# A change to a kernel

A Trainium2 kernel in raw Bass. Each change is traced through the code before it is run; then its result is given, and at the end why.

## The inputs

From the reference program:

~~~python
D_MODEL = 1024
BATCH = 1
SEQ = 256
DEPTH = 2
D_MIX = D_MODEL
D_MLSTM = D_MIX // 2
D_SB = D_MIX - D_MLSTM
H_MLSTM = 4
DH_MLSTM = D_MLSTM // H_MLSTM
H_SB = 8
DH_SB = D_SB // H_SB
CONV_K = 4
MLSTM_CHUNK = 64
SB_BLOCK = 128
P_IN = 4 * D_MLSTM + 2 * H_MLSTM + 3 * D_SB
D_FF_DENSE = 2752
N_EXPERTS = 8
TOP_K = 2
D_FF_EXPERT = 3584
N_DENSE_LAYERS = (DEPTH + 1) // 2
N_MOE_LAYERS = DEPTH // 2
EPS = 1e-6
M_INIT = -1e30
kernel_name = 'hybrid_mlstm_stickbreak_moe'
_drawn_inputs = setup_inputs
def setup_inputs(seed: int = 0) -> dict:
    key = jax.random.key(seed)
    ks = jax.random.split(key, 20)
    f32 = jnp.float32
    nrm = lambda k, shape, fan_in: jax.random.normal(k, shape, f32) * (fan_in ** -0.5)
    return {
        'x': jax.random.normal(ks[0], (BATCH, SEQ, D_MODEL), f32),
        'norm_mix_g': 1.0 + 0.02 * jax.random.normal(ks[1], (DEPTH, D_MODEL), f32),
        'w_in': nrm(ks[2], (DEPTH, D_MODEL, P_IN), D_MODEL),
        'b_igate': 0.1 * jax.random.normal(ks[3], (DEPTH, H_MLSTM), f32),
        'b_fgate': 3.0 + 3.0 * jax.random.uniform(ks[4], (DEPTH, H_MLSTM), f32),
        'conv_w': nrm(ks[5], (DEPTH, CONV_K, 2 * D_MLSTM), CONV_K),
        'conv_b': 0.02 * jax.random.normal(ks[6], (DEPTH, 2 * D_MLSTM), f32),
        'g_mlstm': 1.0 + 0.02 * jax.random.normal(ks[7], (DEPTH, D_MLSTM), f32),
        'g_sb': 1.0 + 0.02 * jax.random.normal(ks[8], (DEPTH, D_SB), f32),
        'w_out': nrm(ks[9], (DEPTH, D_MIX, D_MODEL), D_MIX),
        'norm_ffn_g': 1.0 + 0.02 * jax.random.normal(ks[10], (DEPTH, D_MODEL), f32),
        'ffn_w_gate': nrm(ks[11], (N_DENSE_LAYERS, D_MODEL, D_FF_DENSE), D_MODEL),
        'ffn_w_up': nrm(ks[12], (N_DENSE_LAYERS, D_MODEL, D_FF_DENSE), D_MODEL),
        'ffn_w_down': nrm(ks[13], (N_DENSE_LAYERS, D_FF_DENSE, D_MODEL), D_FF_DENSE),
        'w_router': nrm(ks[14], (N_MOE_LAYERS, D_MODEL, N_EXPERTS), D_MODEL),
        'moe_w_gate': nrm(ks[15], (N_MOE_LAYERS, N_EXPERTS, D_MODEL, D_FF_EXPERT), D_MODEL),
        'moe_w_up': nrm(ks[16], (N_MOE_LAYERS, N_EXPERTS, D_MODEL, D_FF_EXPERT), D_MODEL),
        'moe_w_down': nrm(ks[17], (N_MOE_LAYERS, N_EXPERTS, D_FF_EXPERT, D_MODEL), D_FF_EXPERT),
        'norm_final_g': 1.0 + 0.02 * jax.random.normal(ks[18], (D_MODEL,), f32),
    }
def setup_inputs(seed=0):
    import zlib
    import numpy as np
    out = dict(_drawn_inputs(seed))
    spreads = {}
    factors = {'b_igate': 38.205,
     'conv_b': 3.439,
     'g_mlstm': 2.902,
     'norm_final_g': 8.381,
     'g_sb': 3.972,
     'norm_ffn_g': 3.289}
    for name, (base, spread) in spreads.items():
        noise = np.random.default_rng([zlib.crc32(name.encode()), seed]).standard_normal(out[name].shape)
        drawn = base * np.exp(spread * noise) if base else spread * noise
        out[name] = __import__('jax').numpy.asarray(drawn.astype(out[name].dtype))
    for name, factor in factors.items():
        out[name] = (out[name] * factor).astype(out[name].dtype)
    return out
~~~

## The kernel

This version passes the check below. Parts that the changes do not touch are left out, as marked.

~~~python
from contextlib import ExitStack
import concourse.bass as bass
from concourse import mybir
F32 = mybir.dt.float32
F32R = mybir.dt.float32r
BF16 = mybir.dt.bfloat16
I32 = mybir.dt.int32
U32 = mybir.dt.uint32
ALU = mybir.AluOpType
ACT = mybir.ActivationFunctionType
AX = mybir.AxisListType
P = 128
TT = 2
D = 1024
KC = D // P
DEPTH = 2
HM, DHM = 4, 128
HS, DHS = 8, 64
CONV_K = 4
DM = HM * DHM
GATES = 4 * DM
SBC = GATES + 2 * HM
FG = HM * KC
F_DENSE = 2752
F_EXPERT = 3584
E = 8
FB = 512
NEG = -1e30
EPS = 1e-6
NRAW = 6
NSPLIT = 3
PIECE = 2048
QS, KS, VS, QM, KM, VM, OM = range(7)
BLOCKS = 7
FIRST_COLUMN = [SBC, SBC + 512, SBC + 1024, 0, DM, 2 * DM, 3 * DM]
OUT_PIECES = (2, 3, 0, 1)
MIX_PIECES = 2 * BLOCKS + 4
DENSE_FULL = F_DENSE // FB
TAIL = F_DENSE - DENSE_FULL * FB
FFN_PIECES = 6 * DENSE_FULL + 3
EB = F_EXPERT // FB
# ... lines 42 to 46 left out
HEAD_BANK = (4, 5, 0, 1)
# ... lines 48 to 62 left out
def trunk(nc, x, w_in, b_igate, b_fgate, conv_w, conv_b, g_mlstm, g_sb, w_out,
# ... lines 64 to 68 left out
    with ExitStack() as ctx:
        def sb(name, shape, dt=F32):
            return ctx.enter_context(nc.sbuf_tensor(name, shape, dt))
        def sem(name):
            return ctx.enter_context(nc.semaphore(name))
        raw = sb("raw", [P, NRAW, PIECE])
        whi = sb("whi", [P, NSPLIT, PIECE], F32R)
        wlo = sb("wlo", [P, NSPLIT, PIECE], F32R)
# ... lines 77 to 79 left out
        xT_hi = sb("xT_hi", [P, KC, TT * P], F32R)
        xT_lo = sb("xT_lo", [P, KC, TT * P], F32R)
# ... lines 82 to 96 left out
        rb = sb("rb", [P, TT * P])
# ... lines 98 to 108 left out
        iota_i = sb("iota_i", [P, P], I32)
        iota = sb("iota", [P, P])
        iota_e = sb("iota_e", [P, E])
        top_i = sb("top_i", [P, TT, 8], U32)
# ... lines 113 to 120 stand in the diff
        ssq = sb("ssq", [P, 4])
        ssq_eps = sb("ssq_eps", [P, 2])
        rms = sb("rms", [P, 2])
        rstd = sb("rstd", [P, 2])
        acol = sb("acol", [P, TT, HM])
        emcol = sb("emcol", [P, TT, HM])
        den = sb("den", [P, TT, HM])
# ... lines 128 to 139 left out
        ps = ctx.enter_context(nc.psum_tensor("ps", [P, 8, 512], F32))
# ... lines 141 to 155 left out
        rows = [y[0:HM, r // 2, 256 * (r % 2):256 * (r % 2) + 256] for r in range(4)]
# ... lines 157 to 164 left out
        def turned(s, half, c):
            bank = (0 if (s, half) == (ROUTE_SEAM, 1) else 2) + c // 2
# ... lines 167 to 175 left out
        arrived = [sem(f"arrived{i}") for i in range(NRAW)]
        hi_ready = sem("hi_ready")
        lo_ready = sem("lo_ready")
        piece_used = sem("piece_used")
        x_in = [sem("x_in0"), sem("x_in1")]
        small_in = sem("small_in")
# ... lines 182 to 192 stand in the diff
        hT_hi_ready = sem("hT_hi_ready")
        hT_ready = sem("hT_ready")
        diag_ready = sem("diag_ready")
# ... lines 196 to 209 left out
        wif_hi_ready = sem("wif_hi_ready")
# ... lines 211 to 304 left out
        MIX_SEAM, FFN_SEAM, ROUTE_SEAM = (0, 2), 1, 3
# ... lines 306 to 308 left out
        def _(sp):
            loop = Loop()
            def load(i, parts):
                if loop.reg is not None or i >= NRAW:
                    sp.wait_ge(lo_ready, loop.at("piece", i - NRAW + 1))
                for place, src in parts:
                    sp.dma_start(place, src).then_inc(arrived[i % NRAW], 16)
            def cols(i, w, half, c0, n=FB):
                v = raw[:, i % NRAW, :].rearrange("p (k n) -> p k n", k=4)
                rows_ = w[half * 512:(half + 1) * 512, bass.ds(c0, n)]
                load(i, [(v, rows_.rearrange("(k p) n -> p k n", p=P))])
            def two_rows(i, w, r0):
                v = raw[:, i % NRAW, :].rearrange("p (k n) -> p k n", k=2)
                load(i, [(v, w[bass.ds(r0, 256), :].rearrange("(k p) n -> p k n", p=P))])
            def mixer(l):
# ... lines 324 to 330 stand in the diff
                                sp.dma_start(h[:, t, :], x[0, t * P:(t + 1) * P, :]
                                             ).then_inc(x_in[t], 16)
                for i in range(4):
                    two_rows(n + 2 * BLOCKS + i, w_out[l], 256 * OUT_PIECES[i])
            def first_columns(g, k0, k1):
# ... lines 336 to 354 stand in the diff
            for half in range(2):
                cols(n + half, wg, half, 0)
            for half in range(2):
                cols(n + 2 + half, wu, half, 0)
            with sp.Fori(0, DENSE_FULL - 1) as r:
# ... lines 360 to 368 left out
            c0 = DENSE_FULL * FB
# ... lines 370 to 381 left out
            def job(e, next_rows=False):
# ... lines 383 to 385 left out
                for f in range(EB):
# ... lines 387 to 393 left out
                    if f == 3 and next_rows:
                        sp.wait_ge(x_sent, 16 * 2 * TT)
                        sp.wait_ge(xg_ps, loop.at("half", 2))
# ... lines 397 to 406 left out
            sp.wait_ge(table_ready, 1)
# ... lines 408 to 591 left out
        def _(act):
# ... lines 593 to 595 left out
            def own(ins):
                steps[0] += 1
                ins.then_inc(act_step, 1)
                act.wait_ge(act_step, steps[0])
# ... lines 600 to 605 left out
            def split_upto(i):
                while done[0] <= i:
                    split(done[0])
                    done[0] += 1
# ... lines 610 to 633 left out
            def hT_copy(s, half, to, upto=KC):
                act.wait_ge(hT_ps, 4 * (s - 1) + 2 * half + TT)
                for c in range(min(4, upto - 4 * half)):
                    k = 4 * half + c
                    if s == FFN_SEAM and k == 2 * OUT_PIECES[3]:
                        act.wait_ge(piece_used, MIX_BASE[0] + MIX_PIECES)
                    act.activation(to[:, k, :], turned(s, half, c), ACT.Copy,
                                   scale=gT[:, s, k:k + 1]).then_inc(hT_hi_ready, 1)
            def rb_copy(s):
                act.wait_ge(rb_ps, s // 2 + 1)
                act.activation(rb[:], ps[:, 5, 0:256], ACT.Copy).then_inc(rb_ready, 1)
# ... lines 645 to 659 left out
            def mixer(l):
                n, q, s = MIX_BASE[l], 2 * l, MIX_SEAM[l]
                if l == 0:
                    def xT_high(k0, k1):
                        for k in range(k0, k1):
                            act.activation(xT_hi[:, k, :], xT_f[:, k, :], ACT.Copy,
                                           scale=gT[:, s, k:k + 1]).then_inc(hT_hi_ready, 1)
                    def high_part(i, c0, c1, ready):
                        act.activation(whi[:, i, c0:c1], raw[:, i, c0:c1], ACT.Copy).then_inc(ready, 1)
# ... lines 669 to 692 stand in the diff
                    root(s, 0)
                    square(s, 3)
                    root(s, 1)
                    act.wait_ge(consts, CONSTS)
                else:
                    seam(s)
                split_upto(n + 2)
                def evacuate(b):
                    act.wait_ge(piece_used, n + 2 * b + 2)
                    bank = ps[:, 2 * (b % 2):2 * (b % 2) + 2, :]
# ... lines 703 to 724 left out
                def gate_columns():
                    act.wait_ge(gcol_ps, l + 1)
                    v = ps[:, 6, 64:80].rearrange("p (m t h) -> p m t h", m=2, t=TT)
                    act.activation(acol[:], v[:, 0], ACT.Copy).then_inc(gcol, 1)
# ... lines 729 to 820 left out
            act.dma_start(wif[:].rearrange("p l c -> p (l c)"), w_gates).then_inc(wif_in, 16)
# ... lines 822 to 828 left out
            def gate_silu(f, last_piece, width=512):
                act.wait_ge(piece_used, last_piece)
# ... lines 831 to 837 left out
            def hid_high_dense(f, width=512):
                for t in range(TT):
                    act.wait_ge(dense_hidT, loop.at("half", TT * f + t + 1))
                    act.activation(hid_hi[:, f % 2, 512 * t:512 * t + width], ps[:, 2 + t, 0:width],
                                   ACT.Copy).then_inc(hid_hi_ready, 1)
# ... lines 843 to 847 left out
            for f in range(1, DENSE_FULL):
                for i in range(6):
                    split_upto(n + 4 + 6 * (f - 1) + i + 3)
                    if i == 0:
                        hid_high_dense(f - 1)
# ... lines 853 to 862 stand in the diff
                if i == 2:
                    hid_high_dense(DENSE_FULL, 2 * P)
            mixer(1)
# ... lines 866 to 880 left out
            def gathered(o):
                for half in range(2):
                    act.wait_ge(xg_ps, loop.at("half", 2 * o + half + 1))
                    act.activation(xT_hi[:, 4 * half:4 * half + 4, 0:P],
                                   ps[:, 2 + half, :].rearrange("p (c t) -> p c t", t=P),
                                   ACT.Copy).then_inc(xg_hi_ready, 1)
            def scatter_matrix():
                act.wait_ge(scatT_ps, loop.at("job", 2 - E))
                act.activation(scatT[:], ps[:, 6, 0:256].rearrange("p (t c) -> p t c", t=TT),
                               ACT.Copy).then_inc(scatT_ready, 1)
            def e_silu(i, f):
                act.wait_ge(piece_used, loop.at("piece", n + i + 1))
                act.activation(silu[:, 0:512], ps[:, 2 * (f % 2), :], ACT.Silu).then_inc(e_sil, 1)
            def hid_high(f):
                act.wait_ge(e_hidT, loop.at("block", f + 1))
                if f >= 2:
                    act.wait_ge(piece_used, loop.at("piece", n + down_piece(f - 2, 1, EB) + 1))
                act.activation(hid_hi[:, f % 2, 0:512], ps[:, 4 + f % 2, :], ACT.Copy
                               ).then_inc(e_hid_hi, 1)
            def rest_of_job(then_next):
                for i in range(4, JOB_PIECES + (4 if then_next else 0)):
# ... lines 902 to 914 left out
                    if i == JOB_PIECES - 1:
                        for c in range(2):
                            if c == 0:
                                act.wait_ge(o_sum, loop.at("job", 1))
                            else:
                                act.wait_ge(piece_used, loop.at("piece", n + JOB_PIECES))
# ... lines 921 to 973 left out
        def _(dve):
            loop = Loop()
            done = [0]
            steps = [0]
            def own(ins):
                steps[0] += 1
                ins.then_inc(dve_step, 1)
                dve.wait_ge(dve_step, steps[0])
# ... lines 982 to 986 left out
            def split(i):
                dve.wait_ge(hi_ready, loop.at("piece", i + 1))
                dve.tensor_tensor(wlo[:, i % NSPLIT, :], raw[:, i % NRAW, :],
                                  whi[:, i % NSPLIT, :].bitcast(F32), ALU.subtract).then_inc(lo_ready, 1)
            def split_upto(i):
                while done[0] <= i:
                    split(done[0])
                    done[0] += 1
# ... lines 995 to 1012 left out
                for t in range(TT):
                    dve.tensor_scalar(diag[:, t, :], ident[:], rstd[:, t:t + 1], None, ALU.mult
                                      ).then_inc(diag_ready, 1)
# ... lines 1016 to 1023 stand in the diff
            def seam(s, used, first_piece):
                add_rows(used, s)
                split_upto(first_piece + 1)
# ... lines 1027 to 1040 left out
            def mixer(l):
                n, q, s = MIX_BASE[l], 2 * l, MIX_SEAM[l]
                if l:
                    dve.wait_ge(hid_ready, TT * (DENSE_FULL + 1))
                dve.memset(qkp[:, :, 0:3], 0.0).then_inc(dve_step, 1)
                steps[0] += 1
                if l == 0:
                    def xT_low(k0, k1):
                        for k in range(k0, k1):
                            dve.wait_ge(hT_hi_ready, k + 1)
                            dve.scalar_tensor_tensor(xT_lo[:, k, :], xT_f[:, k, :], gT[:, s, k:k + 1],
                                                     xT_hi[:, k, :].bitcast(F32), ALU.mult,
                                                     ALU.subtract).then_inc(hT_ready, 1)
                    def low_part(i, c0, c1, ready):
                        dve.tensor_tensor(wlo[:, i, c0:c1], raw[:, i, c0:c1],
# ... lines 1056 to 1080 stand in the diff
                    dve.wait_ge(consts, CONSTS)
                else:
                    seam(s, n, n)
                def evacuate(b):
                    dve.wait_ge(piece_used, n + 2 * b + 2)
                    dve.wait_ge(rb_ready, l + 1)
                    bank = ps[:, 2 * (b % 2):2 * (b % 2) + 2, :].rearrange(
# ... lines 1088 to 1091 left out
                    else:
                        g = b - QM
                        to = ksT[:] if b == KS else qkp[:, 4 * g:4 * g + 4, 3:259]
                        ins = dve.tensor_tensor(to, bank, token_scale(4), ALU.mult)
                    ins.then_inc(cols_out, 1)
                def convolve(g, part):
                    dve.wait_ge(cols_out, 4 * l + g + 3)
                    for tap in range(CONV_K):
                        for j in range(2):
# ... lines 1101 to 1107 left out
                            else:
                                dve.wait_ge(dve_step, steps[0] - 1)
                                ins = dve.scalar_tensor_tensor(qkc[:, c, :], src, w, qkc[:, c, :],
                                                               ALU.mult, ALU.add)
                            if (tap, j) == (CONV_K - 1, 1):
                                dve.wait_ge(dve_step, steps[0])
                                ins.then_inc(conv_done, 1)
                            else:
                                ins.then_inc(dve_step, 1)
                                steps[0] += 1
# ... lines 1118 to 1129 stand in the diff
                    own(dve.scalar_tensor_tensor(rows[5], rows[1], 0.0, rows[4],
                                                 ALU.min, ALU.subtract))
                    own(dve.tensor_tensor_scan(rows[2], ones[0:HM, 0:1].to_broadcast([HM, 256]), rows[5], 0.0,
                                               ALU.mult, ALU.add))
                    own(dve.tensor_tensor(rows[6], rows[0], rows[2], ALU.subtract))
                    own(dve.tensor_tensor_scan(rows[3], rows[6], rows[6], NEG,
# ... lines 1136 to 1146 left out
                def soft(p):
# ... lines 1148 to 1151 left out
                    dve.scalar_tensor_tensor(softp[:], ps[:, 4:6, 0:384], 0.0, zt[:], ALU.max,
                                             ALU.add).then_inc(softp_ready, 1)
# ... lines 1154 to 1236 left out
            def add_row(used, s, m):
                if m < 3:
                    dve.wait_ge(sums_out, 3 * (s - 1) + m + 1)
                else:
                    dve.wait_ge(piece_used, used)
                c, t = m // TT, m % TT
                part = h[:, t, 512 * c:512 * c + 512]
                dve.tensor_tensor(part, part, ps[:, 4 + 2 * t + c, :], ALU.add).then_inc(h_ready, 1)
# ... lines 1245 to 1251 left out
            def hidden(f):
                dve.wait_ge(piece_used, loop.at("piece", FFN_BASE + gate_piece(f, 1) + 3))
# ... lines 1254 to 1258 left out
            def hid_low_dense(f, width=512):
                for t in range(TT):
                    dve.wait_ge(hid_hi_ready, loop.at("half", TT * f + t + 1))
                    v = slice(512 * t, 512 * t + width)
                    dve.tensor_tensor(hid_lo[:, f % 2, v], ps[:, 2 + t, 0:width],
                                      hid_hi[:, f % 2, v].bitcast(F32), ALU.subtract
                                      ).then_inc(hid_ready, 1)
            def tail_hidden():
                for t in range(TT):
                    dve.memset(prod[:, 512 * t + P:512 * t + TAIL], 0.0).then_inc(tail_zeros, 1)
                for t in range(TT):
                    dve.wait_ge(sil_ready, TT * DENSE_FULL + t + 1)
# ... lines 1271 to 1280 left out
            with dve.Fori(0, (DENSE_FULL - 1) // 2) as r:
                loop.reg, loop.per = r, {"piece": 12, "half": 2 * TT}
                for f in (1, 2):
                    for i in range(6):
                        split(n + 4 + 6 * (f - 1) + i + 3)
                        if i == 0:
                            hid_low_dense(f - 1)
                        if i == 3:
                            hidden(f)
# ... lines 1290 to 1299 stand in the diff
            hid_low_dense(DENSE_FULL, 2 * P)
            mixer(1)
            s = ROUTE_SEAM
            def split_half(i, part):
                if part == 0:
                    dve.wait_ge(hi_ready, i + 1)
                c = slice(PIECE // 2 * part, PIECE // 2 * (part + 1))
# ... lines 1307 to 1310 left out
                else:
                    ins.then_inc(lo_ready, 1)
# ... lines 1313 to 1330 left out
            for t in range(TT):
                dve.scalar_tensor_tensor(picks_b[:, t], iota_e[:], top_i[:, t, 1:2], rt[:, 3, t],
                                         ALU.is_equal, ALU.add).then_inc(chosen, 1)
# ... lines 1334 to 1460 left out
            dve.tensor_tensor(rt[:, 8], picks_b[:], rt[:, 3], ALU.subtract).then_inc(picked_second, 1)
# ... lines 1462 to 1482 left out
        def _(pe):
            loop = Loop()
            def passes(acc, x_hi, x_lo, w_hi, w_lo, start, stop, weights_move):
                for m, (a, b) in enumerate(((x_hi, w_hi), (x_lo, w_hi), (x_hi, w_lo))):
                    lhs, rhs = (a, b) if weights_move else (b, a)
                    ins = pe.matmul(acc, lhs, rhs, start=start and m == 0, stop=stop and m == 2,
                                    skip_group_check=True)
                return ins
            def piece(i, k):
                pe.wait_ge(lo_ready, loop.at("piece", i + 1))
                return (whi[:, i % NSPLIT, :].rearrange("p (k n) -> p k n", k=k),
                        wlo[:, i % NSPLIT, :].rearrange("p (k n) -> p k n", k=k))
            def keep_busy(n, bank):
                for _ in range(n):
                    pe.matmul(ps[:, bank, 0:P], zero_b[:], zero_b[:], start=True, stop=True,
                              skip_group_check=True)
            def transpose_y(tiles, half, t, bank):
                pe.wait_ge(y_ready, tiles + t + 1)
                for c in range(4):
                    c0 = 512 * half + c * P
# ... lines 1503 to 1505 left out
            def transpose_h(s, half, t):
# ... lines 1507 to 1509 left out
                for c in range(4):
                    c0 = 512 * half + c * P
                    ins = pe.transpose(turned(s, half, c)[:, t * P:(t + 1) * P], h[:, t, c0:c0 + P],
# ... lines 1513 to 1535 stand in the diff
                                     stop=half == 1 and k == 3, weights_move=False)
# ... lines 1537 to 1542 stand in the diff
                    pe.wait_ge(consts, CONSTS)
                pe.wait_ge(diag_ready, TT * (s // 2 + 1))
                for t in range(TT):
                    ins = pe.matmul(ps[:, 5, t * P:(t + 1) * P], ones[:, 0:P], diag[:, t, :], start=True,
                                    stop=True, skip_group_check=True)
                ins.then_inc(rb_ps, 1)
            def pair_sums(l, p):
# ... lines 1550 to 1556 left out
                for a in range(2):
                    z = ps[:, 4 + a, :]
                    if p == 3:
                        later, all_ = tri_neg[:].bitcast(F32), neg1[:].bitcast(F32)
                        pe.matmul(z[:, 0:256], later, softp[:, a, 0:256], start=False, stop=False,
                                  skip_group_check=True)
                        pe.matmul(z[:, P:256], all_, softp[:, a, 256:384], start=False, stop=True,
                                  skip_group_check=True)
                        ins = pe.matmul(z[:, 256:384], later, softp[:, a, 256:384], start=False,
                                        stop=True, skip_group_check=True)
                    else:
                        for part, v in enumerate((soft_hi, soft_lo)):
                            pe.matmul(z[:, 0:384], tri_neg[:], v[:, a, :], start=False, stop=False,
                                      skip_group_check=True)
# ... lines 1571 to 1573 left out
            def columns_out(i, half, bank, between=None):
                hi, lo = piece(i, 4)
                for c in range(4):
                    acc = ps[:, bank + c // 2, 256 * (c % 2):256 * (c % 2) + 256]
# ... lines 1578 to 1585 left out
                ins.then_inc(piece_used, 1)
            def tokens_out(i, half, bank, between=None):
                hi, lo = piece(i, 4)
# ... lines 1589 to 1597 left out
                ins.then_inc(piece_used, 1)
            def two_rows_out(i, hi_of, lo_of, first, last, chunks=(0, 1), tiles=(0, 1), seam=None):
                hi, lo = piece(i, 2)
# ... lines 1601 to 1613 left out
                if 1 in chunks and 1 in tiles:
                    ins.then_inc(piece_used, 1)
            def mixer(l):
                n, q, s = MIX_BASE[l], 2 * l, MIX_SEAM[l]
                def gates():
                    if l == 0:
# ... lines 1620 to 1629 stand in the diff
                    for m, r in ((0, 6), (1, 5)):
                        for t in range(TT):
                            c = 64 + 8 * m + 4 * t
                            ins = pe.transpose(ps[:, 6, c:c + HM], rows[r][:, t * P:(t + 1) * P],
                                               ident[0:HM, 0:HM])
                    ins.then_inc(gcol_ps, 1)
                def head_scores(hd):
# ... lines 1637 to 1645 left out
                    pe.matmul(z[:, 256:384], qkc[:, 4 + hd, P:], qkc[:, hd, P:], start=True,
                              stop=True, skip_group_check=True).then_inc(head_ps, 1)
                def head_values(hd):
# ... lines 1649 to 1653 left out
                    acc = ps[:, HEAD_BANK[hd], :]
# ... lines 1655 to 1658 left out
                    pe.matmul(acc[:, 130:130 + w], pT[:, hd, 2 * P:], vm[:, 1, hd, 0:w],
                              start=False, stop=True, skip_group_check=True).then_inc(num_ps, 1)
                def pair_scores(p):
# ... lines 1662 to 1664 left out
                    for s, z in heads:
                        pe.matmul(z[:, 0:256], ksT[s, p, 0:P], qsT[s, p, :], start=True, stop=False,
                                  skip_group_check=True)
# ... lines 1668 to 1675 left out
                def pair_values(p):
# ... lines 1677 to 1681 left out
                    for a in range(2):
                        s = slice(64 * (2 * p + a), 64 * (2 * p + a) + 64)
                        o0, o1 = slice(64 * a, 64 * a + 64), slice(P + 64 * a, P + 64 * a + 64)
                        pe.matmul(ps[:, 7, o0], aT[:, a, 0:P], vs[:, 0, s], start=True, stop=True,
                                  skip_group_check=True)
                        pe.matmul(ps[:, 7, o1], aT[:, a, P:256], vs[:, 0, s], start=True, stop=False,
                                  skip_group_check=True)
# ... lines 1689 to 1691 left out
                for b in range(BLOCKS):
# ... lines 1693 to 1696 left out
                    elif b == KM:
                        pe.wait_ge(rows_out, 3 * l + 1)
                    elif b >= 2:
                        pe.wait_ge(cols_out, 4 * l + b - 1)
                    for half in range(2):
                        i = 2 * b + half
# ... lines 1703 to 1708 stand in the diff
                        if i == 2 - l:
                            token_scales(s)
                            gates()
# ... lines 1712 to 1722 left out
                def out_rows(i, chunks=(0, 1), tiles=(0, 1)):
                    c0 = 2 * OUT_PIECES[i]
# ... lines 1725 to 1752 left out
            def first_tokens_out(i, half, s):
                hi, lo = piece(i, 4)
# ... lines 1755 to 1766 left out
                ins.then_inc(piece_used, 1)
            def hid_transposes(f, chunks=4):
                for t in range(TT):
                    if f < DENSE_FULL:
                        pe.wait_ge(prod_ready, TT * f + t + 1)
                    else:
                        pe.wait_ge(tail_prod, 2 * t + 2)
                        pe.wait_ge(hid_ready, TT * f)
                    for c in range(chunks):
                        ins = pe.transpose(ps[:, 2 + t, c * P:(c + 1) * P],
                                           prod[:, 512 * t + c * P:512 * t + (c + 1) * P], ident[:])
                    ins.then_inc(dense_hidT, 1)
# ... lines 1779 to 1793 left out
            def down(i, f, between=None):
                pe.wait_ge(hid_ready, TT * (f + 1))
                for half in range(2):
                    def part(v):
# ... lines 1798 to 1803 left out
            gate_up(0)
            for f in range(1, DENSE_FULL):
                gate_up(f)
# ... lines 1807 to 1815 stand in the diff
                for t in range(TT):
                    ts = slice(t * P, (t + 1) * P)
                    for k in range(4):
                        kk = 4 * half + k
                        ins = passes(ps[:, t, 0:2 * TAIL], xT_hi[:, kk, ts], xT_lo[:, kk, ts],
                                     hi[:, k, :], lo[:, k, :], start=half == 0 and k == 0,
                                     stop=half == 1 and k == 3, weights_move=True)
                ins.then_inc(piece_used, 1)
# ... lines 1824 to 1826 left out
            pe.wait_ge(hid_ready, TT * (DENSE_FULL + 1))
            hi, lo = piece(n, 2)
            hv = [v[:, DENSE_FULL % 2, :].rearrange("p (t k c) -> p t k c", t=TT, k=4)
                  for v in (hid_hi, hid_lo)]
            for m in range(4):
                c, t = m // TT, m % TT
                cs = slice(c * 512, (c + 1) * 512)
                for kk in range(2):
                    ins = passes(ps[:, 4 + 2 * t + c, :], hv[0][:, t, kk, :], hv[1][:, t, kk, :],
                                 hi[:, kk, cs], lo[:, kk, cs], start=False, stop=kk == 1,
                                 weights_move=True)
# ... lines 1838 to 1841 left out
            ins.then_inc(piece_used, 1)
            mixer(1)
            s = ROUTE_SEAM
            def logits(k):
                if k < ROUTE_ACT:
                    pe.wait_ge(hT_hi_ready, 8 * s + k + 1)
                else:
                    pe.wait_ge(hT_ready, 8 * s + k - ROUTE_ACT + 1)
                for t in range(TT):
                    ins = pe.matmul(ps[:, 4 + 2 * t, 0:WIDE], xT_f[:, k, t * P:(t + 1) * P],
                                    wr[:, E * k:E * k + WIDE], start=k == 0, stop=k == KC - 1,
                                    skip_group_check=True)
# ... lines 1854 to 1862 left out
            logits(KC - 1).then_inc(route_ps, 1)
# ... lines 1864 to 1867 left out
            pe.matmul(ps[:, 5, 8:16], ones_b[:], ch[:, 0], start=True, stop=False,
                      skip_group_check=True)
            pe.matmul(ps[:, 5, 8:16], tri[:], ch[:, 1], start=False, stop=True, skip_group_check=True)
            for t in range(TT):
                ins = pe.matmul(ps[:, 5, 16:24], ones_b[:], ch[:, t], start=t == 0, stop=t == 1,
                                skip_group_check=True)
# ... lines 1874 to 1876 left out
            def gather(o, first=False):
# ... lines 1878 to 1881 left out
                for c in range(KC):
# ... lines 1883 to 1885 left out
                    to = first_rows(c) if first else ps[:, 2 + c // 4, P * (c % 4):P * (c % 4) + P]
# ... lines 1887 to 2028 left out
~~~

## The check

Each version is built for the chip and then run in the instruction-level simulator with its race detector on. The run must end, and the outputs must be finite and agree with the reference within bounds. A version can fail by a data race, a semaphore race, a deadlock, NaN or inf, wrong values, a read of memory that it has not written, or a refusal by the build. The simulator fills memory that was never written with NaN and refuses most reads of bytes that still belong to an earlier tile.

## Change 1, to the kernel above

~~~diff
--- before.py
+++ after.py
@@ -113,8 +113,8 @@
         eps = sb("eps", [P, 1])
         convp = sb("convp", [P, KC, DEPTH * (CONV_K + 1)])
         wif = sb("wif", [P, DEPTH, 64])
-        wif_hi = sb("wif_hi", [P, DEPTH, 64], F32R)
-        wif_lo = sb("wif_lo", [P, DEPTH, 64], F32R)
+        wif_hl = sb("wif_hl", [P, DEPTH, 4 * FG], F32R)
+        wif_hi, wif_lo = wif_hl[:, :, 0:2 * FG], wif_hl[:, :, 2 * FG:]
         wr = sb("wr", [P, KC * E + WIDE])
         gbias = sb("gbias", [HM, DEPTH, 2])
         gT = sb("gT", [P, 2 * DEPTH, KC])
@@ -182,11 +182,10 @@
         zero_ready = sem("zero_ready")
         ident_ready = sem("ident_ready")
         xc_in = [sem("xc_in0"), sem("xc_in1"), sem("xc_in2")]
+        quarter_in = [sem("quarter_in0"), sem("quarter_in1"), sem("quarter_in2")]
         half_in = [sem("half_in0"), sem("half_in1")]
-        first_hi = sem("first_hi")
-        first_lo = sem("first_lo")
-        second_hi = sem("second_hi")
-        second_lo = sem("second_lo")
+        part_hi = [sem("part_hi0"), sem("part_hi1"), sem("part_hi2")]
+        part_lo = [sem("part_lo0"), sem("part_lo1"), sem("part_lo2")]
         convp_in = sem("convp_in")
         gT_in = sem("gT_in")
         hT_ps = sem("hT_ps")
@@ -324,7 +323,7 @@
                 n = MIX_BASE[l]
                 for b in range(BLOCKS):
                     for half in range(2):
-                        if (l, b) != (0, 0):
+                        if (l, b) != (0, 0) and (l, b, half) != (0, 1, 0):
                             cols(n + 2 * b + half, w_in[l], half, FIRST_COLUMN[b])
                         if (l, b, half) == (0, 1, 0):
                             for t in range(TT):
@@ -336,19 +335,22 @@
                 sp.dma_start(xT_f[:, k0:k1, :],
                              x_columns[:, TT * P * k0:TT * P * k1].rearrange("p (k t) -> p k t", t=TT * P)
                              ).then_inc(xc_in[g], 16)
-            def first_rows_of(i, part, to):
-                sp.dma_start(raw[:, i, PIECE // 2 * part:PIECE // 2 * (part + 1)]
-                             .rearrange("p (k n) -> p k n", k=2),
-                             w_in[0][(4 * i + 2 * part) * P:(4 * i + 2 * part + 2) * P,
-                                     FIRST_COLUMN[0]:FIRST_COLUMN[0] + FB]
+            def first_rows_of(i, k0, k1, to):
+                r0, c0 = 512 * (i % 2), FIRST_COLUMN[i // 2]
+                sp.dma_start(raw[:, i, FB * k0:FB * k1].rearrange("p (k n) -> p k n", k=k1 - k0),
+                             w_in[0][r0 + P * k0:r0 + P * k1, c0:c0 + FB]
                              .rearrange("(k p) n -> p k n", p=P)).then_inc(to, 16)
             first_columns(0, 0, 2)
-            first_rows_of(0, 0, half_in[0])
+            first_rows_of(0, 0, 1, quarter_in[0])
+            first_rows_of(0, 1, 2, quarter_in[1])
             first_columns(1, 2, 4)
-            first_rows_of(0, 1, arrived[0])
+            first_rows_of(0, 2, 3, quarter_in[2])
+            first_rows_of(0, 3, 4, arrived[0])
             first_columns(2, 4, 8)
-            first_rows_of(1, 0, half_in[1])
-            first_rows_of(1, 1, arrived[1])
+            first_rows_of(1, 0, 2, half_in[0])
+            first_rows_of(1, 2, 4, arrived[1])
+            first_rows_of(2, 0, 2, half_in[1])
+            first_rows_of(2, 2, 4, arrived[2])
             mixer(0)
             n = FFN_BASE
             wg, wu, wd = ffn_w_gate[0], ffn_w_up[0], ffn_w_down[0]
@@ -669,24 +671,32 @@
                     act.wait_ge(gT_in, 16)
                     act.wait_ge(xc_in[0], 16)
                     xT_high(0, 2)
-                    act.wait_ge(half_in[0], 16)
-                    high_part(0, 0, 512, first_hi)
-                    high_part(0, 512, 1024, first_hi)
+                    act.wait_ge(quarter_in[0], 16)
+                    high_part(0, 0, FB, part_hi[0])
+                    act.wait_ge(quarter_in[1], 16)
+                    high_part(0, FB, 2 * FB, part_hi[0])
                     act.wait_ge(xc_in[1], 16)
                     xT_high(2, 4)
+                    act.wait_ge(quarter_in[2], 16)
+                    high_part(0, 2 * FB, 3 * FB, part_hi[0])
                     act.wait_ge(arrived[0], 16)
-                    high_part(0, 1024, 1536, first_hi)
-                    high_part(0, 1536, PIECE, hi_ready)
+                    high_part(0, 3 * FB, PIECE, hi_ready)
                     act.wait_ge(xc_in[2], 16)
-                    xT_high(4, 8)
+                    xT_high(4, 6)
+                    act.wait_ge(half_in[0], 16)
+                    high_part(1, 0, FB, part_hi[1])
+                    high_part(1, FB, 2 * FB, part_hi[1])
+                    xT_high(6, 8)
+                    act.wait_ge(arrived[1], 16)
+                    high_part(1, 2 * FB, 3 * FB, part_hi[1])
+                    high_part(1, 3 * FB, PIECE, hi_ready)
                     act.wait_ge(half_in[1], 16)
-                    high_part(1, 0, 1024, second_hi)
-                    act.wait_ge(arrived[1], 16)
-                    high_part(1, 1024, PIECE, hi_ready)
-                    done[0] = 2
-                    split_upto(n + 2)
+                    high_part(2, 0, 2 * FB, part_hi[2])
+                    act.wait_ge(arrived[2], 16)
+                    high_part(2, 2 * FB, PIECE, hi_ready)
+                    done[0] = 3
                     act.wait_ge(wif_in, 16)
-                    act.activation(wif_hi[:], wif[:], ACT.Copy).then_inc(wif_hi_ready, 1)
+                    act.activation(wif_hi, wif[:], ACT.Copy).then_inc(wif_hi_ready, 1)
                     square(s, 0)
                     square(s, 1)
                     square(s, 2)
@@ -853,10 +863,9 @@
                     if i == 1:
                         gate_silu(f, n + gate_piece(f, 1) + 1)
             n += 6 * DENSE_FULL - 2
+            hid_high_dense(DENSE_FULL - 1)
             for i in range(4):
                 split_upto(n + i + 3)
-                if i == 0:
-                    hid_high_dense(DENSE_FULL - 1)
                 if i == 1:
                     gate_silu(DENSE_FULL, n + 2, TAIL)
                     tables("sqrt_and_others")
@@ -1016,8 +1025,7 @@
             def hT_rest(s, half):
                 for c in range(4):
                     k = 4 * half + c
-                    if c % 2 == 0:
-                        dve.wait_ge(hT_hi_ready, 8 * s + k + 2)
+                    dve.wait_ge(hT_hi_ready, 8 * s + k + 1)
                     dve.scalar_tensor_tensor(xT_lo[:, k, :], turned(s, half, c), gT[:, s, k:k + 1],
                                              xT_hi[:, k, :].bitcast(F32), ALU.mult, ALU.subtract
                                              ).then_inc(hT_ready, 1)
@@ -1056,25 +1064,22 @@
                                           whi[:, i, c0:c1].bitcast(F32), ALU.subtract
                                           ).then_inc(ready, 1)
                     dve.wait_ge(gT_in, 16)
-                    xT_low(0, 2)
-                    dve.wait_ge(first_hi, 1)
-                    low_part(0, 0, 512, first_lo)
-                    dve.wait_ge(first_hi, 2)
-                    low_part(0, 512, 1024, first_lo)
-                    xT_low(2, 4)
-                    dve.wait_ge(first_hi, 3)
-                    low_part(0, 1024, 1536, first_lo)
-                    dve.wait_ge(hi_ready, 1)
-                    low_part(0, 1536, PIECE, lo_ready)
-                    xT_low(4, 8)
-                    dve.wait_ge(second_hi, 1)
-                    low_part(1, 0, 1024, second_lo)
-                    dve.wait_ge(hi_ready, 2)
-                    low_part(1, 1024, PIECE, lo_ready)
-                    done[0] = 2
-                    split_upto(n + 2)
+                    for i, x0 in ((0, 0), (0, 2), (1, 4), (1, 6)):
+                        xT_low(x0, x0 + 2)
+                        for c in (x0 % 4, x0 % 4 + 1):
+                            if c < 3:
+                                dve.wait_ge(part_hi[i], c + 1)
+                                low_part(i, FB * c, FB * (c + 1), part_lo[i])
+                            else:
+                                dve.wait_ge(hi_ready, i + 1)
+                                low_part(i, FB * c, PIECE, lo_ready)
+                    dve.wait_ge(part_hi[2], 1)
+                    low_part(2, 0, 2 * FB, part_lo[2])
+                    dve.wait_ge(hi_ready, 3)
+                    low_part(2, 2 * FB, PIECE, lo_ready)
+                    done[0] = 3
                     dve.wait_ge(wif_hi_ready, 1)
-                    dve.tensor_tensor(wif_lo[:], wif[:], wif_hi[:].bitcast(F32), ALU.subtract
+                    dve.tensor_tensor(wif_lo, wif[:], wif_hi.bitcast(F32), ALU.subtract
                                       ).then_inc(wif_ready, 1)
                     dve.wait_ge(ident_ready, 1)
                     token_diagonal(s)
@@ -1118,12 +1123,16 @@
                 def gate_inputs():
                     dve.wait_ge(grow_ps, l + 1)
                     dve.wait_ge(small_in, SMALL)
-                    own(dve.tensor_tensor(rows[1], ps[FG:FG + HM, 7, 0:256], rb[FG:FG + HM, :],
-                                          ALU.mult))
+                    def gate_sum(to, low, r0):
+                        r1 = r0 + 2 * FG
+                        own(dve.tensor_tensor(to, ps[r0:r0 + HM, 7, 0:256], rb[r0:r0 + HM, :], ALU.mult))
+                        own(dve.tensor_tensor(low, ps[r1:r1 + HM, 7, 0:256], rb[r1:r1 + HM, :], ALU.mult))
+                        own(dve.tensor_tensor(to, to, low, ALU.add))
+                    gate_sum(rows[1], rows[3], FG)
                     own(dve.tensor_scalar(rows[1], rows[1], gbias[:, l, 1:2], None, ALU.add))
                     dve.scalar_tensor_tensor(rows[2], rows[1], -1.0, rows[1], ALU.mult, ALU.max
                                              ).then_inc(fabs, 1)
-                    own(dve.tensor_tensor(rows[0], ps[0:HM, 7, 0:256], rb[0:HM, :], ALU.mult))
+                    gate_sum(rows[0], rows[6], 0)
                     own(dve.tensor_scalar(rows[0], rows[0], gbias[:, l, 0:1], None, ALU.add))
                 def gate_rows():
                     dve.wait_ge(flog, l + 1)
@@ -1290,10 +1299,9 @@
             loop.reg = None
             done[0] = n + 4 + 24 + 3
             n += 6 * DENSE_FULL - 2
+            hid_low_dense(DENSE_FULL - 1)
             for i in range(3):
                 split_upto(n + i + 3)
-                if i == 0:
-                    hid_low_dense(DENSE_FULL - 1)
                 if i == 1:
                     dve.wait_ge(piece_used, n + 2)
                     tail_hidden()
@@ -1513,23 +1521,23 @@
                                        ident[:])
                 ins.then_inc(hT_ps, 1)
             def first_columns_out(i, half, s):
-                if i > 1:
+                if i > 2:
                     pe.wait_ge(lo_ready, i + 1)
                 hi, lo = (v[:, i % NSPLIT, :].rearrange("p (k n) -> p k n", k=4) for v in (whi, wlo))
                 for two in range(2):
                     both = (2 * two, 2 * two + 1)
                     order = [(c, k) for c in range(4) for k in both]
-                    if i == 0:
+                    if i < 2:
                         order = [(c, k) for k in both for c in range(4)]
-                    if i == 1:
-                        pe.wait_ge((second_lo, lo_ready)[two], (1, 2)[two])
                     for c, k in order:
                         acc = ps[:, c // 2, 256 * (c % 2):256 * (c % 2) + 256]
                         kk = 4 * half + k
                         if c == 0:
                             pe.wait_ge(hT_ready, 8 * s + kk + 1)
-                            if i == 0:
-                                pe.wait_ge(*((first_lo, k + 1) if k < 3 else (lo_ready, 1)))
+                            if i < 2 and k < 3:
+                                pe.wait_ge(part_lo[i], k + 1)
+                            elif i < 2:
+                                pe.wait_ge(lo_ready, i + 1)
                         ins = passes(acc, xT_hi[:, kk, :], xT_lo[:, kk, :],
                                      hi[:, k, c * P:(c + 1) * P], lo[:, k, c * P:(c + 1) * P],
                                      start=half == 0 and k == 0 and c % 2 == 0,
@@ -1537,6 +1545,17 @@
                     if half == 0 and two == 0 and s:
                         for t in range(TT):
                             transpose_h(s, 1, t)
+                ins.then_inc(piece_used, 1)
+            def second_columns_out(i, bank):
+                hi, lo = (v[:, i % NSPLIT, :].rearrange("p (k n) -> p k n", k=4) for v in (whi, wlo))
+                for two in range(2):
+                    pe.wait_ge((part_lo[2], lo_ready)[two], (1, i + 1)[two])
+                    for c in range(4):
+                        acc = ps[:, bank + c // 2, 256 * (c % 2):256 * (c % 2) + 256]
+                        for k in (2 * two, 2 * two + 1):
+                            ins = passes(acc, xT_hi[:, k, :], xT_lo[:, k, :],
+                                         hi[:, k, c * P:(c + 1) * P], lo[:, k, c * P:(c + 1) * P],
+                                         start=k == 0 and c % 2 == 0, stop=False, weights_move=False)
                 ins.then_inc(piece_used, 1)
             def token_scales(s):
                 if s == 0:
@@ -1620,10 +1639,11 @@
                         pe.wait_ge(consts, CONSTS)
                     pe.wait_ge(wif_ready, 1)
                     for k in range(KC):
-                        w = slice(HM * k, HM * k + FG + HM)
-                        ins = passes(ps[0:FG + HM, 7, 0:256], xT_hi[:, k, :], xT_lo[:, k, :],
-                                     wif_hi[:, l, w], wif_lo[:, l, w],
-                                     start=k == 0, stop=k == KC - 1, weights_move=False)
+                        w = wif_hl[:, l, HM * k:HM * k + 3 * FG + HM]
+                        for m, v in enumerate((xT_hi, xT_lo)):
+                            ins = pe.matmul(ps[0:3 * FG + HM, 7, 0:256], w, v[:, k, :],
+                                            start=k == 0 and m == 0, stop=k == KC - 1 and m == 1,
+                                            skip_group_check=True)
                     ins.then_inc(grow_ps, 1)
                 def gate_columns():
                     pe.wait_ge(grows, l + 1)
@@ -1703,6 +1723,8 @@
                         out_of = tokens_out if b in (VS, VM, OM) else columns_out
                         if b == 0:
                             first_columns_out(n + i, half, s)
+                        elif (l, i) == (0, 2):
+                            second_columns_out(n + i, 2)
                         else:
                             out_of(n + i, half, 2 * (b % 2),
                                    (l, i // 2 - 3) if i in (6, 8, 10) else None)
@@ -1807,9 +1829,8 @@
                 down(n + down_piece(f - 1, 0, DENSE_FULL + 1), f - 1)
             n += 6 * DENSE_FULL - 2
             pe.wait_ge(sil_ready, TT * DENSE_FULL)
+            hid_transposes(DENSE_FULL - 1)
             for half in range(2):
-                if half:
-                    hid_transposes(DENSE_FULL - 1)
                 pe.wait_ge(lo_ready, n + 1)
                 hi, lo = (v[:, n % NSPLIT, 0:8 * TAIL].rearrange("p (k n) -> p k n", k=4)
                           for v in (whi, wlo))
~~~

### Trace

1. Hunks in order.
- wif_hi and wif_lo become halves of one tensor wif_hl, [P, 2, 128], with FG = 32.
- New semaphores quarter_in[0..2], part_hi[0..2], part_lo[0..2]; first_* and second_* go.
- SP mixer skips cols for (0,1,0); first_rows_of loads piece 0 in quarters, pieces 1 and 2 in halves.
- ACT layer-0 start: high parts of pieces 0 to 2 by hand, done[0] = 3.
- ACT: hid_high_dense(4) moves before split_upto(n+3).
- DVE hT_rest: one wait per k.
- DVE layer-0 start: low parts by hand, done[0] = 3.
- DVE gate_inputs: gate_sum reads bank 7 at r0 and r0+64, using rows[3] and rows[6] as scratch.
- DVE: hid_low_dense(4) moves before split_upto(n+3).
- PE first_columns_out: new waits, `i > 2`.
- PE second_columns_out for piece 2, banks 2 and 3.
- PE gates: one 100-column stationary operand into ps[0:100, 7].
- PE: hid_transposes(4) moves before both tail halves.

2. Loads. For i=0, r0=0 and c0=FIRST_COLUMN[0]; i=1, r0=512, same columns; i=2, r0=0, c0=FIRST_COLUMN[1]. This equals `cols(2, w_in[0], 0, FIRST_COLUMN[1])`. Each of arrived[0..2] gets one DMA of 16, so later counts on those semaphores stay as they were. The x loads under `(l, b, half) == (0, 1, 0)` are still issued. The skipped load had no wait, as i=2 < NRAW.

3. ACT start. Each high_part follows the wait on the DMA covering its columns: quarters 0 to 2, arrived[0] for 1536:2048, half_in[0] for 0:1024 of piece 1, arrived[1] for the rest, half_in[1] and arrived[2] for piece 2. part_hi[0] reaches 3, part_hi[1] 3, part_hi[2] 1, hi_ready 3. Each has a single incrementing engine. The removed split(2) took its waits along; whi slot 2 has no earlier user, and the arrival is covered by `act.wait_ge(arrived[2], 16)`.

4. DVE start. Trip (0,0): c=0,1 wait part_hi[0] 1,2. Trip (0,2): c=2 waits 3, c=3 waits hi_ready 1. Trips (1,4) and (1,6) do the same with part_hi[1] and hi_ready 2. xT_low(k) waits hT_hi_ready k+1, and ACT issues xT_high in k order without waiting on DVE, so no cycle forms. lo_ready ends at 3, matching done[0]=3.

5. PE pieces. For i=0,1 the order is k outer; c==0 waits part_lo[i] >= k+1, or lo_ready >= i+1 at k=3. Does `i > 2` drop a needed wait? first_columns_out runs only for b == 0: i=0,1 in layer 0, and MIX_BASE[1], MIX_BASE[1]+1 in layer 1, far above 2. Piece 2: two=0 waits part_lo[2] >= 1 for k=0,1 (columns 0:1024); two=1 waits lo_ready >= 3. The start flag falls on (c=0,k=0) in bank 2 and (c=2,k=0) in bank 3; c=1 and c=3 find cleared bits and overwrite. xT was already awaited through hT_ready 8 in piece 1. piece_used gets one increment. The extra waits inside columns_out are left out.

6. hT_rest. Does the finer wait let DVE and ACT meet in one bank? `turned` gives `bank = (…2) + c // 2`, so c=0 and c=1 share a bank, as do c=2 and c=3; `hT_copy` reads `turned(s, half, c)` for a full 128-partition copy into `to[:, k, :]`. ACT issues c=0..3 back to back, with one wait before the loop and one more only at FFN_SEAM for k = 2*OUT_PIECES[3] = 2. The old wait at c=0 was `8 * s + k + 2`, that is, after both ACT copies of the bank had completed. The new wait for s=1, half=0, c=0 is hT_hi_ready >= 9, met when ACT's copy of k=0 completes. DVE then reads turned(1,0,0) in bank 2 while ACT's copy of k=1 reads turned(1,0,1), also bank 2. No printed wait makes ACT's c=1 copy wait on hT_ready, and DVE's c=0 does not wait for count 10. The same holds for c=2 against c=3 in bank 3, and at every seam calling hT_rest. The Trainium skill's page "PSUM — Partial Sum Buffer" states that a ScalarE read and a VectorE read of one bank and quadrant collide even on disjoint columns, reads against reads included. The data dependency on xT_hi[:, k] is still kept, but the bank exclusion is lost: two engines' accesses to the same bank are unordered.

7. Gates on PE. The operand is columns 4k to 4k+100 of 128; for k=7 that is 28:128, in bounds. wif_hi and wif_lo are both written before wif_ready. Output rows 0:4 are hi input gate, 32:36 hi forget gate, 64:68 column 64+4k, the lo input gate, and 96:100 the lo forget gate. Summing x_hi and x_lo against both gives all four products, one more small term than before. M=100 starts at partition 0, within 128. Whether the builder accepts a 100-column float32r stationary operand is not shown; the Trainium skill does not say.

8. gate_sum. PSUM and rb are read at partitions 0, 32, 64, 96; each instruction has one PSUM input and one SBUF input, and rb holds all 128 partitions from `rb_copy`. The add has both SBUF inputs; rows[1] and rows[3] sit at y[0:HM], while the definitions of rows[4..6] are left out. rows[0] and rows[6] already serve with others in `tensor_tensor(rows[6], rows[0], rows[2])`. Each step is wrapped in own(), so read-after-write is closed. rows[3] and rows[6] are overwritten later in gate_rows by the same engine. ACT's reader behind `fabs` uses rows[2], which gate_sum does not touch. Earlier readers of rows[6] by PE from layer 0 finish long before grow_ps reaches 2, which PE increments afterwards.

9. Dense tail. PE's hid_transposes(4) waits prod_ready 9, 10, which hidden(4) gives inside the DVE loop. It writes banks 2 and 3, last read by `hidden(4)`; the waits on prod_ready 9, 10 close that. ACT's hid_high_dense(4) now waits dense_hidT 9, 10 before split(n+3). Does PE need that split first? It needs only pieces below n for down(3), and those were split in the loop: DVE's done is old n+31 = new n+3. hid_hi slot 0 was last read by down(2), which precedes the transposes on PE. DVE's hid_low_dense(4) waits hid_hi_ready, then splits. No cycle appears. ACT's copy at t=1 reads bank 3 while DVE reads bank 2, different banks.

10. Weighing. The counts close in steps 2 to 5 and 9, and the gate arithmetic holds in 7 and 8. A build refusal of the wider operand or the partition-shifted reads is possible but rests on unseen builder behaviour. The printed fault is step 6: the old pairwise wait matched the two-chunks-per-bank layout exactly, and without it ACT and DVE read the same PSUM bank with nothing ordering them, on every schedule, first at the seam after the layer-0 mixer. The forecast is a PSUM bank conflict reported as a data race.

Verdict before the run: it fails with a data race (chance of passing: 22 in 100).

### Result

The version failed with a data race.

~~~text
PsumBankConflict: PSUM bank conflict (core 0): DVE READ(ps) and the earlier Activation READ(ps) both use PSUM bank 2, partitions 0-31, and nothing orders them: the earlier instruction is Activation instruction #120 and engine DVE is only synchronized with Activation instructions through #119.
Prior Instruction I-1513 : ACT Activation out=[dt.float32r@xT_hi_set+256:[[2048, 128], [1, 256]]] in=[dt.float32@ps_set+1280:[[4096, 128], [1, 256]], 0, dt.float32@gT_set+9:[[32, 128], [1, 1]], 0] func=ActivationFunctionType.Copy  update:S[hT_hi_ready]++1
Current Instruction I-3047 : DVE TensorScalarPtr wait:S[hT_hi_ready]>=9 out=[dt.float32r@xT_lo_set:[[2048, 128], [1, 256]]] in=[dt.float32@ps_set+1024:[[4096, 128], [1, 256]], dt.float32@gT_set+8:[[32, 128], [1, 1]], dt.float32@xT_hi_set:[[2048, 128], [1, 256]]] op0=AluOpType.mult reverse0=False op1=AluOpType.subtract reverse1=False apply_transpose=False is_tensor_scalar_addr=False is_scalar_tensor_tensor=True is_tensor_tensor_scan=False negate_second_output=False  update:S[hT_ready]++1
~~~

## Trying a fix

Step 6 already found this fault. DVE instruction I-3047 waits only for hT_hi_ready>=9 and reads ps_set+1024 in bank 2, while ACT instruction #120, I-1513, reads ps_set+1280 in the same bank. The repair must restore the wait for both ACT copies of each bank.

~~~diff
--- before.py
+++ after.py
@@ -1026,5 +1026,6 @@
                 for c in range(4):
                     k = 4 * half + c
-                    dve.wait_ge(hT_hi_ready, 8 * s + k + 1)
+                    if c % 2 == 0:
+                        dve.wait_ge(hT_hi_ready, 8 * s + k + 2)
                     dve.scalar_tensor_tensor(xT_lo[:, k, :], turned(s, half, c), gT[:, s, k:k + 1],
                                              xT_hi[:, k, :].bitcast(F32), ALU.mult, ALU.subtract
~~~

With the pairwise wait, DVE first touches bank 2 at count 10 and bank 3 at count 12, after both ACT reads of each. This wait is the one of the passing kernel, and ACT issues its copies without waiting on DVE between them, so no cycle is added. The remaining risk is a second fault hidden so far, in the 100-row gate matmul, the scratch rows of gate_sum or the reordered dense tail. Chance of passing: 82 in 100.

The patched version passed the check.

The run confirms that pairing the waits again clears the reported conflict; the patched version was not run on a chip. The patch cures the fault by real ordering. It gives up the per-chunk wait in `hT_rest`, and with it the overlap of the two engines inside one bank. "The repair must restore the wait" is too strong: a wait on `hT_ready` before ACT's second copy of each bank would also order that pair.

## Why change 1 failed

The rule comes from the Trainium skill, "PSUM — Partial Sum Buffer": a ScalarE read and a VectorE read of one bank and quadrant collide even on disjoint columns. Before the change `if c % 2 == 0:` with `8 * s + k + 2` kept them apart. By that page a chip would be harmed where the reads overlap: status 1004 and wrong data for the readers (not run on a chip).

The trace in hindsight. Step 6 decided it, with the right seam, bank and count. The patched version differs from the failing one only in that wait, so the doubts of steps 7, 8 and 10 are settled for the build and the simulator: the 100-column float32r stationary operand and the partition-shifted reads in `gate_sum` are accepted. That settles nothing about the chip. Step 8 rested on the left-out definitions of rows[4..6], step 3 on the left-out body of ACT's `split`, and step 6 on the left-out return line of `turned`. The conflicts predicted for bank 3 and later seams were not reported, as the message names only the first one.

To carry over. When a wait between two engines that access PSUM, for reads or writes, is made finer, map each chunk to its bank and quadrants. Check that every access of one engine to a bank and quadrant is still ordered before or after each access of the other engine to it, by this wait or by another, and not only that the data dependency holds.
